# A change to a kernel

A Trainium2 kernel in Tile. Each change is traced through the code before it is run; then its result is given, and at the end why.

## The inputs

From the reference program:

~~~python
D_MODEL = 1024
BATCH = 1
SEQ = 1024
DEPTH = 2
CHUNK = 64
N_MIXERS = 2
N_RWKV = (DEPTH + 1) // 2
N_SSM = DEPTH // 2
RWKV_HEAD = 64
RWKV_HEADS = D_MODEL // RWKV_HEAD
DECAY_LORA = 64
AAA_LORA = 64
GATE_LORA = 160
GN_EPS = 64e-5
SSM_GROUP = 16
SSM_GROUPS = D_MODEL // SSM_GROUP
SSM_STATE = 64
D_FF = 4 * D_MODEL
DN_ALPHA = (2.0 * DEPTH) ** 0.25
DN_BETA = (8.0 * DEPTH) ** -0.25
LN_EPS = 1e-5
kernel_name = "rwkv7_s5_interleaved_deepnorm_trunk"
~~~

The reference program's inputs, by name, type and shape:

~~~text
x: float32 [1, 1024, 1024]
ln_g: float32 [4, 1024]
ln_b: float32 [4, 1024]
rw_mu: float32 [1, 6, 1024]
rw_w0: float32 [1, 1024]
rw_w1: float32 [1, 1024, 64]
rw_w2: float32 [1, 64, 1024]
rw_a0: float32 [1, 1024]
rw_a1: float32 [1, 1024, 64]
rw_a2: float32 [1, 64, 1024]
rw_g1: float32 [1, 1024, 160]
rw_g2: float32 [1, 160, 1024]
rw_k_k: float32 [1, 1024]
rw_k_a: float32 [1, 1024]
rw_r_k: float32 [1, 16, 64]
rw_wr: float32 [1, 1024, 1024]
rw_wk: float32 [1, 1024, 1024]
rw_wv: float32 [1, 1024, 1024]
rw_wo: float32 [1, 1024, 1024]
rw_lnx_g: float32 [1, 1024]
rw_lnx_b: float32 [1, 1024]
s5_a_re: float32 [1, 64, 64]
s5_a_im: float32 [1, 64, 64]
s5_log_dt: float32 [1, 64]
s5_b_re: float32 [1, 64, 64, 16]
s5_b_im: float32 [1, 64, 64, 16]
s5_c_re: float32 [1, 64, 16, 64]
s5_c_im: float32 [1, 64, 16, 64]
s5_d: float32 [1, 1024]
s5_w_glu: float32 [1, 1024, 2048]
mlp_w1: float32 [2, 1024, 4096]
mlp_w2: float32 [2, 4096, 1024]
~~~

## The kernel

This version passes the check below. Parts that the changes do not touch are left out, as marked.

~~~python
import math
from contextlib import ExitStack, contextmanager
import concourse.bass as bass
import concourse.tile as tile
from concourse import mybir
from concourse.masks import make_identity
F32 = mybir.dt.float32
F32R = mybir.dt.float32r
AF = mybir.ActivationFunctionType
ALU = mybir.AluOpType
AX = mybir.AxisListType
PSUM = bass.MemoryType.PSUM
DRAM = bass.MemoryType.DRAM
C = 1024
T = 1024
HT = 512
KT = 8
L = 64
KB2 = 2
INS1 = 12
INS2 = 13
VSH = (-1, 2, 2, 4, 64)
INS3 = 12
PACE = None
LN1R = -1
WO0R = 99000
S5R = 99500
LNG = (1, 3, 5)
LNT = (2, 5)
TB = 2
LN8R = 400000
MIXR = 100
W0B = 5
ARB = 5
GB = (2, 3, 4)
GV = True
AEN = (0, 0, 0, 0)
SEN = False
KBB = 2
KTB = 4
OB = 2
GTB = 1
LGB = 1
GWT = 'sq'
RK = (6000, 3000, 1000, 2500, 2000, 7000, 2600)
PB = 3
STB = 3
EB = (1, 1, 1, 1, (), 1)
GNG = (0, 0)
XM0 = False
G1L = True
WLG = (3, (), 0, 1)
STO = ()
STE = "scalar"
MIX0R = 1500
EVB = 4
LNU = (6,)
VM = ((0, 1, 3), (1, 3))
DECAY = math.exp(-0.5)
ALPHA = math.sqrt(2.0)
GN_EPS = 64e-5
LN_EPS = 1e-5
PV = ["mu0", "mu1", "mu2", "mu3", "mu4", "mu5", "w0", "a0", "k_k", "k_a", "r_k",
      "g0", "g1", "g2", "g3", "b0", "b1", "b2", "b3", "d"]
def trunk(ctx, tc, A):
    nc = tc.nc
    V, S, G, PE, SP = nc.vector, nc.scalar, nc.gpsimd, nc.tensor, nc.sync
    cp = ctx.enter_context(tc.tile_pool(name="cp", bufs=1))
    dr = ctx.enter_context(tc.tile_pool(name="dr", bufs=1, space=DRAM))
    wp = ctx.enter_context(tc.tile_pool(name="wp", bufs=3))
    ap = ctx.enter_context(tc.tile_pool(name="ap", bufs=1))
    tp = ctx.enter_context(tc.tile_pool(name="tp", bufs=2))
    pd = ctx.enter_context(tc.tile_pool(name="pd", bufs=3, space=PSUM))
    pl = ctx.enter_context(tc.tile_pool(name="pl", bufs=1, space=PSUM))
    pa = ctx.enter_context(tc.tile_pool(name="pa", bufs=2, space=PSUM))
    pc = ctx.enter_context(tc.tile_pool(name="pc", bufs=2, space=PSUM))
    @contextmanager
    def rank(base):
        keep = tc.cur_priority
        tc.cur_priority = base
        yield
        tc.cur_priority = keep
    kctx = ctx.enter_context(ExitStack())
    kp = kctx.enter_context(tc.tile_pool(name="kp", bufs=1))
    ident = cp.tile([128, 128], F32, name="ident")
    make_identity(nc, ident)
    pv = cp.tile([128, len(PV), KT], F32, name="pv")
    SP.dma_start(pv, A["pv"])
    pvh = kp.tile([128, 2, KT], F32, name="pvh")
    V.tensor_scalar(pvh, pv[:, 6:8], 0.5, None, op0=ALU.mult)
    kam = kp.tile([128, KT], F32, name="kam")
    V.tensor_scalar(kam, pv[:, PV.index("k_a")], -1.0, 1.0, op0=ALU.mult, op1=ALU.add)
    half = cp.tile([128, 1], F32, name="half")
    V.memset(half, 0.5)
    mum = kp.tile([128, 6, KT], F32, name="mum")
    V.tensor_scalar(mum, pv[:, 0:6], -1.0, 1.0, op0=ALU.mult, op1=ALU.add)
    def vec(n, k):
        i = PV.index(n)
        return pv[:, i, k : k + 1]
    ones_c = cp.tile([128, 128], F32, name="ones_c")
    V.memset(ones_c, 1.0 / C)
    hsel = kp.tile([128, 2], F32, name="hsel")
# ... lines 103 to 105 left out
    rksel = kp.tile([128, KT, 2], F32, name="rksel")
# ... lines 107 to 110 left out
    cmask = kp.tile([128, 8, L], F32, name="cmask")
    V.memset(cmask, 1.0)
    V.memset(cmask[:, :, 0:1], 0.0)
    sel = cp.tile([128, 2, 64], F32, name="sel")
    V.tensor_copy(sel, ident.rearrange("p (n e) -> p e n", e=2))
    mhalf = cp.tile([128, 64], F32, name="mhalf")
    V.memset(mhalf, -0.5)
    esum = kp.tile([128, 8], F32, name="esum")
    V.tensor_reduce(esum, ident.rearrange("p (b u) -> p b u", u=16), axis=AX.X, op=ALU.add)
    emask = kp.tile([128, 2], F32, name="emask")
    V.tensor_reduce(emask, esum.rearrange("p (b e) -> p e b", e=2), axis=AX.X, op=ALU.add)
    amask = kp.tile([128, 1, 2, L], F32, name="amask")
    V.memset(amask, 1.0)
    for p0 in (0, 64):
        for j, base in ((0, -1), (1, 0)):
# ... lines 126 to 129 left out
            )
    def split(src, hi, lo, e=None):
        S.copy(hi, src)
        (e or V).tensor_sub(lo, src, hi.bitcast(F32))
    def turn(out, x, idt, upper):
        if upper:
            PE.matmul(out, x, idt, start=True, stop=True)
        else:
            PE.transpose(out, x, idt)
    nw = [0]
    low = {}
    def wload(src, kt, n, key=None):
        step = 512 // n
        out = []
        for k0 in range(0, kt, step):
            kept = low.get((key, k0)) if key else None
            raw = wp.tile([128, step, n], F32, tag="wraw", name="wraw", bufs=2)
            SP.dma_start(raw, src[:, k0 : k0 + step])
            hi = wp.tile([128, step, n], F32R, tag="whi", name="whi")
            lo = wp.tile([128, step, n], F32R, tag="wlo", name="wlo")
            nw[0] += 1
            if kept is not None:
                SP.dma_start(lo.bitcast(F32).rearrange("p k n -> p (k n)"), kept)
                S.copy(hi, raw)
            else:
                split(raw, hi, lo, G if nw[0] % WLG[0] in WLG[1] and WLG[2] <= nw[0] < WLG[3] else V)
                if key:
                    low[key, k0] = dr.tile([128, 512], F32, name=f"low{len(low)}")
                    SP.dma_start(low[key, k0], lo.bitcast(F32).rearrange("p k n -> p (k n)"))
            out += [(hi[:, k], lo[:, k]) for k in range(step)]
        return out
    def inorder(prods):
        for x, y in zip(prods, prods[1:]):
            tc.add_manual_dep(y.ins, x.ins.name, mybir.DependencyInfo(
                mybir.DependencyClass.NoSync, mybir.DependencyReason.DATA), reason="order")
    bulk, hops = [], []
    ST = getattr(nc, STE)
    def mmb(p, w, x, **kw):
        bulk.append((PE.matmul(p, w, x, **kw).ins, x.shape[-1]))
    def mm3(p, whi, wlo, xh, xl, first, last):
        mmb(p, whi, xh, start=first, stop=False)
        mmb(p, whi, xl, start=False, stop=False)
        mmb(p, wlo, xh, start=False, stop=last)
    def pace(first, pauses, step):
        at, lim = 0, []
        for m, names in enumerate(hops):
            at += first if m == 0 else pauses[m - 1]
            for nm in names:
                lim.append((at, nm))
                at += step[m]
        done, j = 0, -1
        for ins, n in bulk:
            while j + 1 < len(lim) and lim[j + 1][0] <= done:
                j += 1
            if j >= 0 and done < at:
                tc.add_manual_dep(ins, lim[j][1], mybir.DependencyInfo(
                    mybir.DependencyClass.NoSync, mybir.DependencyReason.DATA), reason="pace")
            done += n
    def dense(p, w, xs):
        n = len(xs)
        for k in range(n):
            mm3(p, w[k][0], w[k][1], xs[k][0], xs[k][1], k == 0, k == n - 1)
    def optile(H, hl):
        if H == 1:
            return sp.tile([128, HT], F32R, tag="oB" + hl, name="oB" + hl, bufs=8)
        return ap.tile([128, HT], F32R, tag="oA" + hl, name="oA" + hl, bufs=8)
    def operand(src, H=0, e=None):
        h, l = optile(H, "h"), optile(H, "l")
        split(src, h, l, e)
        return h, l
    def psd():
        return pd.tile([128, HT], F32, tag="d", name="d")
    names = ["r", "k", "sg", "a", "g", "y"]
    scr = {n: dr.tile([C, T], F32, name="s_" + n) for n in names}
    scr["v"] = dr.tile([T, C], F32, name="s_v")
    carry_p = kp.tile([128, 3], F32, name="carry_p")
    pick = kp.tile([128, 2, 128], F32, name="pick")
# ... lines 207 to 209 left out
    def rwkv_proj(H):
        t0 = H * HT
        xs = []
        def wraw(nm, k0):
            w = wp.tile([128, 4, 128], F32, tag="wraw", name="wsc", bufs=2)
            SP.dma_start(w, A[nm][:, k0 : k0 + 4])
            return w
        first = []
        for k in range(KT):
            t = ap.tile([128, HT + 1], F32, tag="xs", name="xs", bufs=8)
            if H == 0:
                V.memset(t[:, 0:1], 0.0)
                SP.dma_start(t[:, 1:], A["xT"][k * 128 : (k + 1) * 128, 0:HT])
                if k == 0:
                    first = [wraw("wa1", k0) for k0 in (0, 4)]
            else:
                SP.dma_start(t, A["xT"][k * 128 : (k + 1) * 128, t0 - 1 : t0 + HT])
            xs.append(t)
        def spare(tag, n, bufs, pool=kp):
            t = pool.tile([128, n, HT], F32R, tag=tag, name="oS", bufs=bufs)
            return [t[:, k] for k in range(n)]
        def spare0():
            t = spare("vsa", 2, 2) + spare("vsa", 2, 2)
            for _ in range(4):
                t += spare("kbt", 1, KTB)
            t += [stash[:, k, l] for k in (1, 2, 3) for l in range(2)]
            t += spare("o", 1, OB) + spare("o", 1, OB)
            return [(t[2 * k], t[2 * k + 1]) for k in range(KT)]
        def mixes(j, dst=None):
            for k in range(KT):
                m = tp.tile([128, HT], F32, tag="m", name="m")
# ... lines 241 to 243 left out
                else:
                    m2 = tp.tile([128, HT], F32, tag="ev", name="m2", bufs=EVB)
# ... lines 246 to 264 left out
        def scaled(nm, parts):
            p = psd()
            n = 128 // len(parts)
            for k0 in range(0, KT, 4):
# ... lines 269 to 272 left out
                hi = wp.tile([128, 4, 128], F32R, tag="whi", name="whi")
                lo = wp.tile([128, 4, 128], F32R, tag="wlo", name="wlo")
# ... lines 275 to 278 left out
        def shifted(nm, ci, js):
            p1 = scaled(nm, [mum[:, j] for j in js])
            p2 = scaled(nm, [pv[:, j] for j in js])
            e = tp.tile([128, HT], F32, tag="ev", name="e2", bufs=EVB)
            S.copy(e, p2)
            hd = tp.tile([128, HT], F32, tag="ev", name="hd", bufs=EVB)
# ... lines 285 to 291 left out
        def half_sigmoid(t):
            S.activation(t, t, AF.Identity, bias=half, scale=0.5)
        hd = shifted("wa1", 0, (1, 4))
        S.activation(hd[0:64], hd[0:64], AF.Tanh)
        if H == 0:
            stash = ap.tile([128, 2 * KB2, 2, HT], F32R, tag="q", name="stash", bufs=1)
# ... lines 298 to 302 left out
        def gate_c():
            p = scaled("g1c", [mum[:, 5], pv[:, 5]])
            e = tp.tile([128, HT], F32, tag="ev", name="e2", bufs=EVB)
# ... lines 306 to 313 left out
            hd = tp.tile([128, HT], F32, tag="ev", name="hd", bufs=EVB)
# ... lines 315 to 319 left out
        def gate_a():
            hd = shifted("g1a", 1, (5,))
            S.activation(hd, hd, AF.Tanh, scale=0.5)
            half_sigmoid(hd)
            split(hd, *gx)
        for f in ((gate_a, gate_c) if G1L else (gate_c, gate_a)):
            f()
        def store_out(out, n, e):
            (ST if out in STO else SP).dma_start(scr[out][n * 128 : (n + 1) * 128, t0 : t0 + HT], e)
        w2, wg = [None], [None, None]
        def rates(n):
# ... lines 331 to 337 left out
            for j, out in ((0, "sg"), (1, "a")):
                e = tp.tile([128, HT], F32, tag="ev", name="ev", bufs=EVB)
# ... lines 340 to 342 left out
        def gate(n):
            if n % 4 == 0:
                wg[0] = wload(A["g2a"][:, n // 4], 4, 128, f"g2a{n}")
                rawb = wp.tile([128, 512], F32, tag="wraw", name="w2raw", bufs=2)
                SP.dma_start(rawb, A["g2b"][:, n * 128 : n * 128 + 512])
                wg[1] = wp.tile([128, 512], F32R, tag="whi", name="w2st")
# ... lines 349 to 354 left out
            e = tp.tile([128, HT], F32, tag="ev", name="ev", bufs=EVB)
            S.copy(e, p)
            store_out("g", n, e)
        def square(wn, out, xm, n):
            p = psd()
            w = [x for k0 in (0, 4) for x in wload(A[wn][n][:, k0 : k0 + 4], 4, 128, f"{wn}{n}-{k0}")]
            dense(p, w, xm)
            e = tp.tile([128, HT], F32, tag="ev", name="ev", bufs=EVB)
            S.copy(e, p)
            store_out(out, n, e)
        def squares(wn, out, xm, n):
            pp = [psd(), psd()]
            for k0 in (0, 4):
                ws = [wload(A[wn][n + j][:, k0 : k0 + 4], 4, 128, f"{wn}{n + j}-{k0}") for j in range(2)]
                for k in range(4):
                    for j in range(2):
                        mm3(pp[j], *ws[j][k], *xm[k0 + k], k0 + k == 0, k0 + k == KT - 1)
            for j in range(2):
                e = tp.tile([128, HT], F32, tag="ev", name="ev", bufs=EVB)
                S.copy(e, pp[j])
                store_out(out, n + j, e)
# ... lines 376 to 407 left out
        for cb in range(4):
# ... lines 409 to 421 left out
            for h in range(2):
                e = tp.tile([128, 2, 256], F32, tag="ev", name="evv", bufs=EVB)
# ... lines 424 to 430 left out
    NC, NP = 4, 4
# ... lines 432 to 436 left out
    def elem(m):
        D = Unit()
        D.m, D.H, D.q, D.t0 = m, m // 4, m % 2, (m // 2) * 256
        D.KB, D.AR, D.o, D.vsa = [], [], {}, {}
        D.bo = kp.tile([128, NC, NP], F32, tag="bo", name="bo", bufs=3)
        D.PL = kp.tile([128, NC, NP], F32, tag="PL", name="PL", bufs=3)
        for j in range(2):
            n0 = 4 * D.q + 2 * j
            ld = {}
            for nm in ("k", "sg", "a", "r"):
                t = kp.tile([128, 512], F32, tag="ld" + nm, name="ld" + nm, bufs=EB[3] if nm in EB[4] else 1)
# ... lines 448 to 451 left out
            def v3(t):
                return t.rearrange("p (c l) -> p c l", l=L)
            def per(i):
                return slice(256 * i, 256 * i + 256)
            def ci(t):
                return t[:, :, 2 * j : 2 * j + 2].rearrange("p c i -> p i c")
            sq = kp.tile([128, HT], F32, tag="sq", name="sq", bufs=EB[0])
            kk = kp.tile([128, HT], F32, tag="kk", name="kk", bufs=EB[1])
# ... lines 460 to 462 left out
            ps = pa.tile([128, HT], F32, tag="a", name="pss")
            for tt in range(4):
                PE.matmul(ps[:, tt * 2 : tt * 2 + 2], sq[:, tt * 128 : (tt + 1) * 128], hsel, start=True, stop=True)
            rn = kp.tile([128, 8], F32, tag="rn", name="rn", bufs=2)
# ... lines 467 to 470 left out
            pn = pa.tile([128, HT], F32, tag="a", name="pn")
# ... lines 472 to 475 left out
            E = kp.tile([128, 8, L + 1], F32, tag="E", name="E", bufs=EB[5])
# ... lines 477 to 480 left out
            kf = kp.tile([128, HT], F32, tag="kf", name="kf", bufs=EB[2])
# ... lines 482 to 485 left out
            ar = kp.tile([128, 8, 2, L], F32, tag="AR", name="AR", bufs=ARB)
            kb = kp.tile([128, 8, 2, L], F32, tag="KB", name="KB", bufs=KBB)
# ... lines 488 to 495 left out
            pb = pa.tile([128, HT], F32, tag="a", name="pb")
# ... lines 497 to 505 left out
    def amat(D):
        shp = [128, 2, NC, NP, 2, L]
        if D.m in (1, 3, 5):
            at = ap.tile(shp, F32, tag="q", name="AT2", bufs=1)
        else:
            at = kp.tile(shp, F32, tag="AT", name="AT", bufs=1)
        D.at = at
        for j in range(2):
            for c2 in range(2):
                pp = [pa.tile([128, 2, 2, 128], F32, tag="a", name="pA") for h in range(2)]
# ... lines 516 to 527 left out
    def kbtrans(D):
        D.kbt = {}
        for j in range(2):
            for c2 in range(2):
                p = pc.tile([128, 2, 2, 128], F32, tag="c", name="pT")
                for cc in range(2):
                    for i in range(2):
                        PE.transpose(p[:, cc, i], D.KB[j][:, 4 * i + 2 * c2 + cc].rearrange("p j l -> p (j l)"), ident)
                t = kp.tile([128, 2, 2, 128], F32, tag="kbt", name="kbt", bufs=KTB)
                S.copy(t, p)
                D.kbt[j, c2] = t
    def invert(D):
        at = D.at
        xa = kp.tile([128, 32, 32], F32, tag="xa", name="xa", bufs=1)
        x1 = kp.tile([128, 2, 16, 32], F32, tag="x1", name="x1", bufs=1)
        tmp = x1[:, 0].rearrange("p u j -> p (u j)")
        blk = x1[:, 1]
        xh = pl.tile([128, HT], F32, tag="l", name="xh")
        xv = xh.rearrange("p (t j) -> p t j", t=32)
        xt = kp.tile([128, 16, L], F32, tag="XT", name="XT", bufs=2)
# ... lines 548 to 568 left out
        pv1 = pl2 = pl.tile([128, HT], F32, tag="l", name="pv1").rearrange("p (u j) -> p u j", u=16)
# ... lines 570 to 591 left out
    def pct(name):
        return pc.tile([128, HT], F32, tag="c", name=name)[:, 0:256].rearrange("p (i v) -> p i v", i=NP)
    def chain(D, half):
        q, AR, at, xt = D.q, D.AR, D.at, D.xt
        if half == 0:
            hops.append([])
        vsa = kp.tile([128, 2, 2, NP, 64], F32, tag="vsa", name="vsa", bufs=2)
# ... lines 599 to 604 left out
        if st is None:
            st = kp.tile([128, NP, 64], F32, tag="st", name="st", bufs=STB)
            V.memset(st, 0.0)
        o = kp.tile([128, 2, NP, 64], F32, tag="o", name="o", bufs=OB)
        for cl in range(2):
            c = 2 * half + cl
            hop = []
            def arc(i, k):
                return AR[i // 2][:, 4 * (i % 2) + c, k]
# ... lines 614 to 618 left out
            R = o[:, cl]
# ... lines 620 to 629 left out
            stn = kp.tile([128, NP, 64], F32, tag="st", name="st", bufs=STB)
# ... lines 631 to 643 left out
    def gnorm(D, half):
        def gwt(shape, name):
            if D.m < 4:
                return tp.tile(shape, F32, tag="la", name=name, bufs=2)
            return kp.tile(shape, F32, tag=GWT, name=name, bufs=1)
# ... lines 649 to 652 left out
        sm = kp.tile([128, 8], F32, tag="sm", name="sm", bufs=2)
        V.tensor_reduce(sm, og, axis=AX.X, op=ALU.add)
# ... lines 655 to 658 left out
        vr = kp.tile([128, 8], F32, tag="sm", name="vr", bufs=2)
        V.tensor_reduce(vr, sq, axis=AX.X, op=ALU.add)
# ... lines 661 to 664 left out
        if half == 0:
            D.lg = kp.tile([128, 2, 256], F32, tag="lg", name="lg", bufs=LGB)
# ... lines 667 to 681 left out
        gt = kp.tile([128, NP, 128], F32, tag="gt", name="gt", bufs=GTB)
        SP.dma_start(gt, scr["g"][rows, t0 : t0 + 128].rearrange("(i p) t -> p i t", p=128))
        p = pc.tile([128, HT], F32, tag="c", name="py").rearrange("p (u h c l) -> p u h c l", u=2, h=2, c=2)
# ... lines 685 to 688 left out
        SP.dma_start(scr["y"][rows, t0 : t0 + 128].rearrange("(i p) t -> p i t", p=128), gt)
    def run(gen):
        for _ in gen:
            pass
# ... lines 693 to 704 left out
        last = None
# ... lines 706 to 744 left out
    def htile(H):
        if H == 0:
            return ap.tile([128, HT + 1], F32, tag="xs", name="hA", bufs=8)[:, 0:HT]
        return sp.tile([128, HT], F32, tag="hB", name="hB", bufs=8)
    def layer_norm(h, gi, H, split_out=True):
        g, b = f"g{gi}", f"b{gi}"
        def lt(name, tag="la"):
            return tp.tile([128, HT], F32, tag=tag, name=name, bufs=2)
        def plt(name):
            return pl.tile([128, HT], F32, tag="l", name=name)
        a, b2 = lt("sa"), lt("sb")
        G.tensor_add(a, h[0], h[1])
        G.tensor_add(a, a, h[2])
        V.tensor_add(b2, h[3], h[4])
        for t in h[5:7]:
            V.tensor_add(b2, b2, t)
        V.tensor_add(b2, b2, h[7])
        V.tensor_add(a, a, b2)
        pm = plt("pm")
        PE.matmul(pm, ones_c, a, start=True, stop=True)
        for t in h:
            V.tensor_sub(t, t, pm)
        sa = [lt("sq0"), lt("sq1")]
        for k, t in enumerate(h):
            if k < 2:
                S.activation(sa[k], t, AF.Square)
            else:
                q = lt("sq", "m")
                S.activation(q, t, AF.Square)
                (G if k % 2 else V).tensor_add(sa[k % 2], sa[k % 2], q)
        V.tensor_add(sa[0], sa[0], sa[1])
        pq = plt("pq")
        for t in range(4):
            PE.matmul(pq[:, t : t + 1], sa[0][:, t * 128 : (t + 1) * 128], ones_c[:, 0:1], start=True, stop=True)
        rs = tp.tile([128, 4], F32, tag="rs", name="rs")
        V.tensor_scalar(rs, pq[:, 0:4], LN_EPS, None, op0=ALU.add)
        G.tensor_tensor(rs, rs, mhalf[:, 0:4], op=ALU.pow)
        rb = lt("rb").rearrange("p (t n) -> p t n", t=4)
        S.copy(rb, rs.unsqueeze(2).broadcast_to([128, 4, 128]))
        pr = plt("pr")
        for t in range(4):
            PE.transpose(pr[:, t * 128 : (t + 1) * 128], rb[:, t], ident)
        ops = []
        for k, t in enumerate(h):
            V.tensor_mul(t, t, pr)
            S.activation(t, t, AF.Identity, bias=vec(b, k), scale=vec(g, k))
            if split_out:
                ops.append(operand(t, H, G if k in LNG else V))
        return ops
    def last_norm(h, gi, c):
        g, b = f"g{gi}", f"b{gi}"
        HW = HT // 2
        cs = slice(HW * c, HW * c + HW)
        hc = [t[:, cs] for t in h]
        ab = tp.tile([128, 2, HW], F32, tag="la", name="sab", bufs=2)
        a, b2 = ab[:, 0], ab[:, 1]
        G.tensor_add(a, hc[0], hc[1])
        G.tensor_add(a, a, hc[2])
        V.tensor_add(b2, hc[3], hc[4])
        V.tensor_add(b2, b2, hc[5])
        pm = pl.tile([128, HT], F32, tag="l", name="pm")[:, 0:HW]
        parts = [a, b2, hc[6], hc[7]]
        for k, x in enumerate(parts):
            PE.matmul(pm, ones_c, x, start=k == 0, stop=k == 3)
        sab = tp.tile([128, 2, HW], F32, tag="la", name="sq01", bufs=2)
        for k, t in enumerate(hc):
            V.tensor_sub(t, t, pm)
            if k < 2:
                S.activation(sab[:, k], t, AF.Square)
            else:
                q = tp.tile([128, HT], F32, tag="m", name="sq")[:, 0:HW]
                S.activation(q, t, AF.Square)
                (G if k in LNT else V).tensor_add(sab[:, int(k in LNT)], sab[:, int(k in LNT)], q)
        pq = pl.tile([128, HT], F32, tag="l", name="pq")
        for t in range(2):
            for j in range(2):
                PE.matmul(pq[:, t : t + 1], sab[:, j, t * 128 : (t + 1) * 128], ones_c[:, 0:1], start=j == 0, stop=j == 1)
        rs = tp.tile([128, 4], F32, tag="rs", name="rs")[:, 0:2]
        V.tensor_scalar(rs, pq[:, 0:2], LN_EPS, None, op0=ALU.add)
        G.tensor_tensor(rs, rs, mhalf[:, 0:2], op=ALU.pow)
        rb = tp.tile([128, 4, 128], F32, tag="la", name="rb", bufs=2)
        S.copy(rb[:, 0:2], rs.unsqueeze(2).broadcast_to([128, 2, 128]))
        pr = pl.tile([128, HT], F32, tag="l", name="pr")
        for j in range(2):
            PE.transpose(pr[:, j * 128 : (j + 1) * 128], rb[:, j], ident)
        for k, t in enumerate(hc):
            V.tensor_mul(t, t, pr[:, 0:HW])
            if k in LNU:
                G.tensor_scalar(t, t, vec(g, k), vec(b, k), op0=ALU.mult, op1=ALU.add)
            else:
                S.activation(t, t, AF.Identity, bias=vec(b, k), scale=vec(g, k))
            SP.dma_start(A["out"][k * 128 : (k + 1) * 128, HT + HW * c : HT + HW * c + HW], t)
    def yload(H):
        ys = []
        for k in range(KT):
            y = tp.tile([128, HT], F32, tag="m", name="yl")
            SP.dma_start(y, scr["y"][k * 128 : (k + 1) * 128, H * HT : (H + 1) * HT])
            ys.append(operand(y, H))
        return ys
    def wo(H):
        t0 = H * HT
        ys = yload(H)
        hs = []
        for n in range(KT):
            p = psd()
            dense(p, wload(A["wo"][n], KT, 128), ys)
            h = htile(H)
            SP.dma_start(h, A["xT"][n * 128 : (n + 1) * 128, t0 : t0 + HT])
            V.scalar_tensor_tensor(h, h, ALPHA, p, op0=ALU.mult, op1=ALU.add)
            hs.append(h)
        return hs
    def mlp(i, H, h, xo):
        nb = 32 // KB2
        nw = 512 // KB2
        qs = {}
        def up(b):
            qs[b] = []
            for n in range(KB2):
                p = psd()
                dense(p, wload(A["mw1"][i, b * KB2 + n], KT, 128), xo)
                r = tp.tile([128, HT], F32, tag="ev", name="rl", bufs=EVB)
                S.activation(r, p, AF.Relu)
                G.tensor_mul(r, r, r)
                qt = qbuf[:, n + KB2 * (b % 2)]
                split(r, qt[:, 0], qt[:, 1])
                qs[b].append((qt[:, 0], qt[:, 1]))
        def down(b, cs=slice(0, HT)):
            for n2 in range(C // nw):
                w = wload(A["mw2"][i, b, n2], KB2, nw)
                for n in range(nw // 128):
                    p = psd()[:, cs]
                    dense(p, [(x[:, n * 128 : (n + 1) * 128], y[:, n * 128 : (n + 1) * 128]) for x, y in w],
                          [(x[:, cs], y[:, cs]) for x, y in qs[b]])
                    z = h[n2 * (nw // 128) + n][:, cs]
                    if b == 0:
                        V.scalar_tensor_tensor(z, z, ALPHA, p, op0=ALU.mult, op1=ALU.add)
                    else:
                        V.tensor_add(z, z, p)
        up(0)
        last = TB if i == 1 and H == 1 else 0
        for b in range(nb - last):
            if b + 1 < nb:
                up(b + 1)
            down(b)
            yield
        if last:
            for b in range(nb - last + 1, nb):
                up(b)
            for c in range(2):
                for b in range(nb - last, nb):
                    down(b, slice(256 * c, 256 * c + 256))
                yield
    def glu(H, h):
        ys = yload(H)
        for n in range(KT):
            p1, p2 = psd(), psd()
            dense(p2, wload(A["glu"][KT + n], KT, 128), ys)
            s = tp.tile([128, HT], F32, tag="ev", name="sgl", bufs=EVB)
            S.activation(s, p2, AF.Tanh, scale=0.5)
            G.tensor_scalar(s, s, 0.5, 0.5, op0=ALU.mult, op1=ALU.add)
            dense(p1, wload(A["glu"][n], KT, 128), ys)
            V.tensor_mul(s, s, p1)
            V.scalar_tensor_tensor(h[n], h[n], ALPHA, s, op0=ALU.mult, op1=ALU.add)
    SL = 8
    NSC = HT // SL
    tT = dr.tile([KT, 128, 2, 4, 128], F32, name="tT")
    tB = dr.tile([KT, 128, 4, 2, 128], F32, name="tB")
    tC = dr.tile([KT, 128, 4, 2, 128], F32, name="tC")
    def s5_tables():
        n = [0]
        def t32():
            n[0] += 1
            return pp.tile([128, 32], F32, name=f"q{n[0]}")
        pw = pp.tile([128, 2, 32, 9], F32, name="pw")
        dt, lr, li, mg, th, sn, cs, tq, tr = (t32() for _ in range(9))
        SP.dma_start(dt, A["s5ldt"])
        SP.dma_start(lr, A["s5are"])
# ... lines 922 to 927 left out
        MG = 12582912.0
        V.tensor_scalar(tq, th, 1.0 / (2 * math.pi), MG, op0=ALU.mult, op1=ALU.add)
        V.tensor_scalar(tq, tq, -MG, None, op0=ALU.add)
        c1 = 6.28125
        c2 = 0.0019350051879882812
        c3 = 2 * math.pi - c1 - c2
        for cc in (c1, c2, c3):
            V.scalar_tensor_tensor(th, tq, -cc, th, op0=ALU.mult, op1=ALU.add)
        V.tensor_scalar(th, th, 0.5, None, op0=ALU.mult)
        V.tensor_scalar(th, th, math.pi / 2, -math.pi / 2, op0=ALU.min, op1=ALU.max)
        S.activation(sn, th, AF.Sin)
        V.tensor_scalar(cs, th, -1.0, math.pi / 2, op0=ALU.mult, op1=ALU.add)
        V.tensor_scalar(cs, cs, math.pi, None, op0=ALU.min)
        S.activation(cs, cs, AF.Sin)
        V.tensor_mul(tq, sn, cs)
        V.tensor_mul(tr, sn, sn)
        V.tensor_scalar(tq, tq, 2.0, None, op0=ALU.mult)
        V.tensor_scalar(tr, tr, -2.0, 1.0, op0=ALU.mult, op1=ALU.add)
        V.memset(pw[:, 0, :, 0], 1.0)
        V.memset(pw[:, 1, :, 0], 0.0)
        V.tensor_mul(pw[:, 0, :, 1], mg, tr)
        V.tensor_mul(pw[:, 1, :, 1], mg, tq)
        for j in (1, 2, 4):
            sp_ = [128, 2, 32, j]
            w1, w2 = (pp.tile([128, 2, 32, 4], F32, tag=nm, name=nm, bufs=1)[:, :, :, 0:j] for nm in ("wx", "wy"))
# ... lines 953 to 957 left out
        for l in range(4):
# ... lines 959 to 962 left out
            else:
# ... lines 964 to 967 left out
                V.tensor_mul(im, re1, im1)
                V.tensor_scalar(im, im, 2.0, None, op0=ALU.mult)
            V.tensor_copy(aw[:, l, :, 1], re)
            V.tensor_scalar(bw[:, l, :, 0], im, -1.0, None, op0=ALU.mult)
        den, nr, cr, ci = mg, dt, cs, tr
        V.tensor_mul(den, lr, lr)
        V.tensor_mul(tq, li, li)
        V.tensor_add(den, den, tq)
        V.reciprocal(den, den)
        V.tensor_scalar(nr, pw[:, 0, :, 1], -1.0, None, op0=ALU.add)
        ni = pw[:, 1, :, 1]
        V.tensor_mul(cr, nr, lr)
# ... lines 980 to 986 left out
        kpads = [pp.tile([128, 4, 16, 16], F32, name=f"kpad{j}") for j in range(2)]
        for kpad in kpads:
            G.memset(kpad[:, :, 0:8], 0.0)
        bc = pp.tile([128, 2, 2, 32, 16], F32, name="bc")
# ... lines 991 to 993 left out
        bb, b2, c2 = (pp.tile([128, 2, 32, 16], F32, name=nm) for nm in ("bb", "b2", "c2"))
# ... lines 995 to 1004 left out
        c1 = bc[:, 1]
        S.mul(c1[:, 1], c1[:, 1], -1.0)
        for f in range(KT):
            gs = slice(4 * f, 4 * f + 4)
            kpad = kpads[f % 2]
            ca = pp.tile([128, 4, 2, 9, 16], F32, tag="ca", name="ca", bufs=1)
            bp = pp.tile([128, 4, 2, 8, 16], F32, tag="bp", name="bp", bufs=1)
            def expand(dst, x, y, npow):
                S.copy(dst[:, :, :, 0], x[:, :, gs].rearrange("p r g c -> p g r c"))
                w = pp.tile([128, 4, 2, 8, 16], F32, tag="tw", name="tw", bufs=1)[:, :, :, 0 : npow - 1]
                sh4 = [128, 4, npow - 1, 16]
                pr_, pi_ = (pw[:, k, gs, 1:npow].unsqueeze(3).broadcast_to(sh4) for k in range(2))
                for ri in range(2):
                    V.tensor_mul(dst[:, :, ri, 1:], pr_, x[:, ri, gs].unsqueeze(2).broadcast_to(sh4))
                    V.tensor_mul(w[:, :, ri], pi_, y[:, ri, gs].unsqueeze(2).broadcast_to(sh4))
                V.tensor_add(dst[:, :, :, 1:], dst[:, :, :, 1:], w)
# ... lines 1021 to 1023 left out
            p = pa.tile([128, 4, 128], F32, tag="a", name="pk")
# ... lines 1025 to 1038 left out
            bs = pp.tile([128, 4, 2, 128], F32, tag="bs", name="bs", bufs=1)
            for hf in range(2):
                p = pa.tile([128, 2, 2, 128], F32, tag="a", name="pb2")
# ... lines 1042 to 1047 left out
    def s5(H, h):
        hb = s5p.tile([128, 32, 2, NSC + 1], F32, tag="hb", name="hb", bufs=1)
# ... lines 1050 to 1054 left out
        for f2 in range(4):
            u1 = s5p.tile([128, 2, 8, 4, 16], F32, tag="u1", name="u1", bufs=2)
            for j in range(2):
                p = pa.tile([128, 4, 128], F32, tag="a", name="pu1")
                src = h[2 * f2 + j].rearrange("p (m s) -> p s m", s=4)
                for s in range(4):
                    PE.transpose(p[:, s], src[:, 3 - s], ident)
                S.copy(u1[:, j].rearrange("p g s c -> p s g c"), p.rearrange("p s (g c) -> p s g c", g=8))
            for j in range(2):
                f = 2 * f2 + j
                p = pc.tile([128, HT], F32, tag="c", name="pu2").rearrange("p (g n) -> p g n", g=8)
                for g in range(8):
                    for e in range(2):
                        PE.matmul(p[64 * (1 - e) : 64 * (1 - e) + 64, g], u1[:, j, g].rearrange("p s c -> p (s c)"),
                                  sel[:, e], start=True, stop=True)
                u = s5p.tile([128, 8, NSC], F32, tag="ug", name="ug", bufs=8)
                S.copy(u, p)
                ug.append(u)
                tb = s5p.tile([128, 4, 2, 128], F32, tag="tab", name="tb", bufs=4)
                SP.dma_start(tb, tB[f])
                p = pa.tile([128, 4, 2, NSC], F32, tag="a", name="pbu")
                for g2 in range(4):
                    for ri in range(2):
                        for par in range(2):
                            qs = slice(64 * par, 64 * par + 64)
                            PE.matmul(p[qs, g2, ri], tb[:, g2, ri, qs], u[:, 2 * g2 + par], start=True, stop=True)
                S.copy(hb[:, 4 * f : 4 * f + 4, :, 1:], p)
        def advance(dst, src, l):
            n = len(range(*dst.indices(NSC + 1)))
            for e, g0, g1 in ((V, 0, 16), (G, 16, 32)) if n > 16 else ((V, 0, 32),):
                shp = [128, g1 - g0, 2, n]
                t1, t2 = (s5p.tile([128, 1024], F32, tag="u1", name=nm, bufs=2)[:, 0 : (g1 - g0) * 2 * n].rearrange(
                    "p (g r n) -> p g r n", g=g1 - g0, r=2) for nm in ("t1", "t2"))
                x = hb[:, g0:g1, :, src]
                e.tensor_mul(t1, x, aw[:, l, g0:g1].unsqueeze(3).broadcast_to(shp))
                for ri in range(2):
                    e.tensor_mul(t2[:, :, ri], x[:, :, 1 - ri],
                                 bw[:, l, g0:g1, ri : ri + 1].broadcast_to([128, g1 - g0, n]))
                e.tensor_add(t1, t1, t2)
                y = hb[:, g0:g1, :, dst]
                e.tensor_add(y, y, t1)
        for l in range(3):
            d = 1 << l
            advance(slice(2 * d, NSC + 1, 2 * d), slice(d, NSC, 2 * d), l)
        for c in range(8, NSC + 1, 8):
            advance(slice(c, c + 1), slice(c - 8, c - 7), 3)
        for l in (2, 1, 0):
            d = 1 << l
            advance(slice(d, NSC, 2 * d), slice(0, NSC - d, 2 * d), l)
        if H == 0:
            carry[0] = sp.tile([128, 32, 2], F32, tag="cy", name="cy", bufs=1)
            V.tensor_copy(carry[0], hb[:, :, :, NSC])
        for f2 in range(4):
            y1 = s5p.tile([128, SL, 4, 2, 16], F32, tag="u1", name="y1", bufs=2)
            tabs = []
            for f in (2 * f2, 2 * f2 + 1):
                tt = s5p.tile([128, 2, 512], F32, tag="tab", name="tt", bufs=4)
                SP.dma_start(tt, tT[f].rearrange("p two g n -> p two (g n)"))
                tcm = s5p.tile([128, 4, 2, 128], F32, tag="tab", name="tcm", bufs=4)
                SP.dma_start(tcm, tC[f])
                tabs.append((f, tt.rearrange("p two (g n) -> p two g n", g=4), tcm))
            pp = [r.tile([128, HT], F32, tag=t, name="py").rearrange("p (g n) -> p g n", g=4)
                  for r, t in ((pc, "c"), (pa, "a"))]
            for g2 in range(4):
                for par in range(2):
                    for j, (f, tv, tcm) in enumerate(tabs):
                        PE.matmul(pp[par][64 * j : 64 * j + 64, g2], ug[f][:, 2 * g2 + par], tv[:, par, g2],
                                  start=g2 == 0, stop=False, skip_group_check=True)
            prods = []
            for g2 in range(4):
                for ri in range(2):
                    for j, (f, tv, tcm) in enumerate(tabs):
                        for par in range(2):
                            qs = slice(64 * par, 64 * par + 64)
                            prods.append(PE.matmul(pp[par][64 * j : 64 * j + 64, g2], hb[qs, 4 * f + g2, ri, 0:NSC],
                                                   tcm[qs, g2, ri], start=False, stop=ri == 1, skip_group_check=True))
            inorder(prods)
            for par in range(2):
                S.copy(y1[:, :, :, par].rearrange("p t g c -> p g t c"), pp[par].rearrange("p g (t c) -> p g t c", t=SL))
            for j in range(2):
                f = 2 * f2 + j
                js = slice(64 * j, 64 * j + 64)
                p = pl.tile([128, HT], F32, tag="l", name="pyt").rearrange("p (t n) -> p t n", t=SL)
                for t in range(SL):
                    PE.transpose(p[:, t], y1[js, t].rearrange("p g r c -> p (g r c)"), ident[js, js])
                y = s5p.tile([128, HT], F32, tag="yg", name="yg", bufs=1)
                V.scalar_tensor_tensor(y.rearrange("p (c t) -> p t c", t=SL), h[f].rearrange("p (c t) -> p t c", t=SL),
                                       vec("d", f), p, op0=ALU.mult, op1=ALU.add)
                S.activation(y, y, AF.Gelu_apprx_tanh)
                SP.dma_start(scr["y"][f * 128 : (f + 1) * 128, H * HT : (H + 1) * HT], y)
    def store(H, h):
        for k in range(KT):
            SP.dma_start(A["out"][k * 128 : (k + 1) * 128, H * HT : (H + 1) * HT], h[k])
    core()
    kctx.close()
    sp = ctx.enter_context(tc.tile_pool(name="sp", bufs=1))
    aw = sp.tile([128, 4, 32, 2], F32, name="aw")
    bw = sp.tile([128, 4, 32, 2], F32, name="bw")
    qbuf = ap.tile([128, 2 * KB2, 2, HT], F32R, tag="q", name="qbuf", bufs=1)
    tc.cur_priority = 200000
    hA, xo = first_out
    ma = mlp(0, 0, hA, xo)
    for _ in range(INS1):
        next(ma)
    hB = wo(1)
    with rank(99000):
        xoB = layer_norm(hB, 0, 1)
    run(ma)
    with tc.tile_pool(name="pp", bufs=1) as pp:
        with rank(S5R):
            s5_tables()
    s5p = ctx.enter_context(tc.tile_pool(name="s5p", bufs=1))
    with rank(99000):
        layer_norm(hA, 1, 0, False)
    with rank(99300):
        s5(0, hA)
    mb = mlp(0, 1, hB, xoB)
    for _ in range(INS3):
        next(mb)
    glu(0, hA)
    with rank(99000):
        xo = layer_norm(hA, 2, 0)
    run(mb)
    with rank(99000):
        layer_norm(hB, 1, 1, False)
    with rank(99400):
        s5(1, hB)
    ma = mlp(1, 0, hA, xo)
    for _ in range(INS2):
        next(ma)
    glu(1, hB)
    with rank(99000):
        xoB = layer_norm(hB, 2, 1)
    run(ma)
    with rank(99000):
        layer_norm(hA, 3, 0, False)
    store(0, hA)
    mb = mlp(1, 1, hB, xoB)
    for _ in range(32 // KB2 - TB + 1):
        next(mb)
    with rank(LN8R):
        last_norm(hB, 3, 0)
    run(mb)
    with rank(99000):
        last_norm(hB, 3, 1)
    if PACE:
        pace(*PACE)
def layout(inp):
# ... lines 1203 to 1209 left out
    lnx = np.stack([g["rw_lnx_g"][0], g["rw_lnx_b"][0]])
    def blocks(w, n, kt=KT):
        return w.reshape(kt, 128, w.shape[1] // n, n).transpose(2, 1, 0, 3)
    for nm in ("wr", "wk"):
        out[nm] = blocks(g["rw_" + nm][0], 128)
    def gperm(w):
        return w.reshape(-1, 2, 2, 2, 2, 64)[:, :, :, :, ::-1].transpose(0, 1, 2, 4, 3, 5).reshape(-1, C)
    out["wo"] = blocks(gperm(g["rw_wo"][0].T).T, 128)
    def hperm(w):
        return w.reshape(-1, 2, 4, 2, 64).transpose(0, 1, 3, 2, 4).reshape(-1, C)
    out["lnx"] = hperm(lnx)
    out["wv"] = blocks(hperm(g["rw_wv"][0]), 256)
    out["wa1"] = blocks(np.concatenate([g["rw_w1"][0], g["rw_a1"][0]], 1), 128)[0]
    w = g["rw_g1"][0]
    out["g1a"] = blocks(w[:, :128], 128)[0]
    out["g1c"] = blocks(np.concatenate([w[:, 128:]] * 4, 1), 128)[0]
    out["wa2"] = np.concatenate([g["rw_w2"][0], g["rw_a2"][0]], 0).reshape(128, 2, 4, 128)
    w = gperm(g["rw_g2"][0])
    out["g2a"] = w[:128].reshape(128, 2, 4, 128)
    out["g2b"] = np.concatenate([w[128:]] * 4, 0)
    out["mw1"] = np.stack([blocks(w, 128) for w in g["mlp_w1"]])
    nw = 512 // KB2
    out["mw2"] = g["mlp_w2"].reshape(2, 32 // KB2, KB2, 128, C // nw, nw).transpose(0, 1, 4, 3, 2, 5)
    out["glu"] = blocks(g["s5_w_glu"][0], 128)
    def states(a):
        return a.reshape((32, 2, 64) + a.shape[2:]).transpose((1, 2, 0) + tuple(range(3, a.ndim + 1))).reshape((128, 32) + a.shape[2:])
# ... lines 1236 to 1242 left out
def kernel(**inputs):
# ... lines 1244 to 1246 left out
    arrays = {f"in_{n}_dram": a for n, a in layout(inputs).items()}
    nc = bacc.Bacc("TRN2", target_bir_lowering=False, num_devices=1)
    aps = {n[3:-5]: nc.dram_tensor(n, a.shape, mybir.dt.from_np(a.dtype), kind="ExternalInput").ap()
           for n, a in arrays.items()}
    aps["out"] = nc.dram_tensor("out_0_dram", (C, T), F32, kind="ExternalOutput").ap()
    with tile.TileContext(nc, schedule_with_timeline_sim=True) as tc, ExitStack() as ctx:
        trunk(ctx, tc, aps)
    r = run_bass_kernel_spmd(nc, [arrays], core_ids=[0])
    return np.ascontiguousarray(r.results[0]["out_0_dram"].T)[None]
~~~

## The check

Each version is built for the chip and then run in the instruction-level simulator with its race detector on. The run must end, and the outputs must be finite and agree with the reference within bounds. A version can fail by a data race, a semaphore race, a deadlock, NaN or inf, wrong values, a read of memory that it has not written, or a refusal by the build. The simulator fills memory that was never written with NaN and refuses most reads of bytes that still belong to an earlier tile. Tile gives a tile its slot at its first write; tiles of one tag take their slots in the order in which the code first writes them, while other ready work may be reordered; a deadlock over slots is found when the kernel is built. The race detector takes semaphore waits and drains, with what follows from them, as order. Queue order serves between TensorE's matmuls and transposes, except in the row-tile case below; on another engine it does not order a compute instruction's write after an earlier compute instruction's read, whatever the distance. It also counts as data races, when nothing orders them, two engines on one PSUM bank and 32-partition quadrant, reads included; two matmuls from different row tiles of one tiling mode into one bank and quadrant; and two Pool instructions in which different Q7 cores both read or both write the same 16 partitions, the cores being counted from each operand's start partition. A wait on an engine's compute instruction covers its earlier compute instructions. Most reads of SBUF or PSUM bytes last written under another tensor's name are refused, padding included.

## Change 1, to the kernel above

~~~diff
--- before.py
+++ after.py
@@ -28,6 +28,7 @@
 LNG = (1, 3, 5)
 LNT = (2, 5)
 TB = 2
+JB = 3
 LN8R = 400000
 MIXR = 100
 W0B = 5
@@ -853,8 +854,7 @@
             V.scalar_tensor_tensor(h, h, ALPHA, p, op0=ALU.mult, op1=ALU.add)
             hs.append(h)
         return hs
-    def mlp(i, H, h, xo):
-        nb = 32 // KB2
+    def blocks(i, h, xo, qbuf):
         nw = 512 // KB2
         qs = {}
         def up(b):
@@ -868,7 +868,7 @@
                 qt = qbuf[:, n + KB2 * (b % 2)]
                 split(r, qt[:, 0], qt[:, 1])
                 qs[b].append((qt[:, 0], qt[:, 1]))
-        def down(b, cs=slice(0, HT)):
+        def down(b, first=False, cs=slice(0, HT)):
             for n2 in range(C // nw):
                 w = wload(A["mw2"][i, b, n2], KB2, nw)
                 for n in range(nw // 128):
@@ -876,24 +876,95 @@
                     dense(p, [(x[:, n * 128 : (n + 1) * 128], y[:, n * 128 : (n + 1) * 128]) for x, y in w],
                           [(x[:, cs], y[:, cs]) for x, y in qs[b]])
                     z = h[n2 * (nw // 128) + n][:, cs]
-                    if b == 0:
+                    if first:
                         V.scalar_tensor_tensor(z, z, ALPHA, p, op0=ALU.mult, op1=ALU.add)
                     else:
                         V.tensor_add(z, z, p)
+        return up, down
+    def mlp(i, h, xo, qbuf):
+        nb = 32 // KB2
+        up, down = blocks(i, h, xo, qbuf)
         up(0)
-        last = TB if i == 1 and H == 1 else 0
-        for b in range(nb - last):
+        for b in range(nb):
             if b + 1 < nb:
                 up(b + 1)
-            down(b)
+            down(b, b == 0)
             yield
-        if last:
-            for b in range(nb - last + 1, nb):
-                up(b)
-            for c in range(2):
-                for b in range(nb - last, nb):
-                    down(b, slice(256 * c, 256 * c + 256))
-                yield
+    def both(i, hP, hQ, P, Q, tops, first):
+        nw = 512 // KB2
+        P1, P2, Q2 = P[0:4], P[4:8], Q[4:8]
+        T1, T2, T3, T4 = tops
+        qs = {}
+        def raw(pool, tag, f, k0):
+            t = pool.tile([128, 4, 128], F32, tag=tag, name="raw", bufs=2)
+            SP.dma_start(t, A["mw1"][i, f][:, k0 : k0 + 4])
+            return t
+        def weights(t):
+            hi = wp.tile([128, 4, 128], F32R, tag="whi", name="whi")
+            lo = wp.tile([128, 4, 128], F32R, tag="wlo", name="wlo")
+            split(t, hi, lo)
+            return hi, lo
+        def product(p, t, xs, add=False):
+            hi, lo = weights(t)
+            for k in range(4):
+                for j, (w, x) in enumerate(((hi, xs[k][0]), (hi, xs[k][1]), (lo, xs[k][0]))):
+                    PE.matmul(p, w[:, k], x, start=not add and k + j == 0, stop=k == 3 and j == 2, skip_group_check=True)
+        def ev(name):
+            return tp.tile([128, HT], F32, tag="ev", name=name, bufs=EVB)
+        def power(dst, x):
+            S.activation(dst, x, AF.Relu)
+            G.tensor_mul(dst, dst, dst)
+            qh, ql = (jp.tile([128, HT], F32R, tag=nm, name=nm, bufs=6) for nm in ("qh", "ql"))
+            split(dst, qh, ql)
+            return qh, ql
+        def up(b):
+            f1, f2 = 2 * b, 2 * b + 1
+            r11, r12 = raw(wp, "wraw", f1, 0), raw(wp, "wraw", f1, 4)
+            r21, r22 = raw(tp, "m", f2, 0), raw(tp, "m", f2, 4)
+            s1, s2 = (tp.tile([128, 4, 128], F32, tag="la", name=nm, bufs=2) for nm in ("s1", "s2"))
+            G.tensor_add(s1, r21, r22)
+            G.tensor_sub(s2, s1, r11)
+            pa_ = psd()
+            product(pa_, r11, P1)
+            m1 = ev("m1")
+            S.copy(m1, pa_)
+            pb_ = psd()
+            product(pb_, s2, T2)
+            V.tensor_add(m1, pb_, m1)
+            product(pa_, r12, P2, True)
+            r = ev("rl")
+            c1 = power(r, pa_)
+            G.tensor_sub(r21, r11, r21)
+            pc_ = psd()
+            product(pc_, r21, T3)
+            u3 = ev("u3")
+            V.tensor_add(u3, pc_, m1)
+            pd_ = psd()
+            product(pd_, s1, T1)
+            m5 = ev("m5")
+            S.copy(m5, pd_)
+            G.tensor_sub(s2, r12, s2)
+            pe_ = psd()
+            product(pe_, r22, T4)
+            G.tensor_add(m5, m5, u3)
+            V.tensor_sub(u3, u3, pe_)
+            product(pd_, s2, Q2, True)
+            V.tensor_add(m1, pd_, m1)
+            c2, c4, c3 = power(u3, u3), power(m5, m5), power(m1, m1)
+            qs[b] = (c1, c2), (c3, c4)
+        def down(b):
+            for n2 in range(C // nw):
+                w = wload(A["mw2"][i, b, n2], KB2, nw)
+                for n in range(nw // 128):
+                    for h, q, fresh in ((hP, qs[b][0], b == first), (hQ, qs[b][1], False)):
+                        p = psd()
+                        dense(p, [(x[:, n * 128 : (n + 1) * 128], y[:, n * 128 : (n + 1) * 128]) for x, y in w], q)
+                        z = h[n2 * (nw // 128) + n]
+                        if fresh:
+                            V.scalar_tensor_tensor(z, z, ALPHA, p, op0=ALU.mult, op1=ALU.add)
+                        else:
+                            V.tensor_add(z, z, p)
+        return up, down
     def glu(H, h):
         ys = yload(H)
         for n in range(KT):
@@ -1150,10 +1221,13 @@
     sp = ctx.enter_context(tc.tile_pool(name="sp", bufs=1))
     aw = sp.tile([128, 4, 32, 2], F32, name="aw")
     bw = sp.tile([128, 4, 32, 2], F32, name="bw")
-    qbuf = ap.tile([128, 2 * KB2, 2, HT], F32R, tag="q", name="qbuf", bufs=1)
+    def qtile():
+        return ap.tile([128, 2 * KB2, 2, HT], F32R, tag="q", name="qbuf", bufs=1)
+    NB = 32 // KB2
     tc.cur_priority = 200000
+    qbuf = qtile()
     hA, xo = first_out
-    ma = mlp(0, 0, hA, xo)
+    ma = mlp(0, hA, xo, qbuf)
     for _ in range(INS1):
         next(ma)
     hB = wo(1)
@@ -1163,38 +1237,80 @@
     with tc.tile_pool(name="pp", bufs=1) as pp:
         with rank(S5R):
             s5_tables()
-    s5p = ctx.enter_context(tc.tile_pool(name="s5p", bufs=1))
+    sctx = ctx.enter_context(ExitStack())
+    s5p = sctx.enter_context(tc.tile_pool(name="s5p", bufs=1))
     with rank(99000):
         layer_norm(hA, 1, 0, False)
     with rank(99300):
         s5(0, hA)
-    mb = mlp(0, 1, hB, xoB)
-    for _ in range(INS3):
-        next(mb)
-    glu(0, hA)
-    with rank(99000):
-        xo = layer_norm(hA, 2, 0)
-    run(mb)
+    run(mlp(0, hB, xoB, qbuf))
     with rank(99000):
         layer_norm(hB, 1, 1, False)
     with rank(99400):
         s5(1, hB)
-    ma = mlp(1, 0, hA, xo)
-    for _ in range(INS2):
-        next(ma)
+    sctx.close()
+    jp = ctx.enter_context(tc.tile_pool(name="jp", bufs=1))
+    glu(0, hA)
+    with rank(99000):
+        xo = layer_norm(hA, 2, 0)
+    t3 = []
+    for k in range(4):
+        t = jp.tile([128, HT], F32, tag="qh", name="t3", bufs=6)
+        G.tensor_sub(t, hA[k + 4], hA[k])
+        t3.append(t)
     glu(1, hB)
     with rank(99000):
         xoB = layer_norm(hB, 2, 1)
-    run(ma)
+    ua, da = blocks(1, hA, xo, qbuf)
+    ua(0)
+    for b in range(JB - 1):
+        ua(b + 1)
+        da(b, b == 0)
+    tops = [[], [], [], []]
+    t3b = qtile()
+    with rank(99100):
+        for k in range(4):
+            a = tp.tile([128, HT], F32, tag="m", name="ta")
+            V.tensor_sub(a, xo[k][0].bitcast(F32), hB[k])
+            V.tensor_add(a, a, xo[k][1].bitcast(F32))
+            d = [jp.tile([128, HT], F32R, tag="t1", name="t1", bufs=8) for _ in range(2)]
+            split(a, *d)
+            tops[0].append(d)
+            a = tp.tile([128, HT], F32, tag="m", name="tb")
+            G.tensor_add(a, t3[k], hB[k])
+            d = [jp.tile([128, HT], F32R, tag="t2", name="t2", bufs=8) for _ in range(2)]
+            split(a, *d)
+            tops[1].append(d)
+            G.tensor_sub(a, a, hB[k + 4])
+            tops[3].append(operand(a))
+        for k in range(4):
+            d = t3b[:, k, 0], t3b[:, k, 1]
+            split(t3[k], *d)
+            tops[2].append(d)
+    uj, dj = both(1, hB, hA, xoB, xo, tops, JB)
+    uj(JB)
+    da(JB - 1, JB == 1)
+    for b in range(JB + 1, NB):
+        uj(b)
+        dj(b - 1)
+    qbuf = qtile()
+    ub, db = blocks(1, hB, xoB, qbuf)
+    ub(0)
+    dj(NB - 1)
     with rank(99000):
         layer_norm(hA, 3, 0, False)
     store(0, hA)
-    mb = mlp(1, 1, hB, xoB)
-    for _ in range(32 // KB2 - TB + 1):
-        next(mb)
-    with rank(LN8R):
-        last_norm(hB, 3, 0)
-    run(mb)
+    for b in range(JB - TB):
+        ub(b + 1)
+        db(b)
+    for b in range(JB - TB + 1, JB):
+        ub(b)
+    for c in range(2):
+        for b in range(JB - TB, JB):
+            db(b, False, slice(256 * c, 256 * c + 256))
+        if c == 0:
+            with rank(LN8R):
+                last_norm(hB, 3, 0)
     with rank(99000):
         last_norm(hB, 3, 1)
     if PACE:
~~~

### Trace

1. The diff, hunk by hunk.
   - `JB = 3` is a new constant.
   - `mlp` is split into `blocks(i, h, xo, qbuf)` and a generator. `down` takes `first` and `cs`; tags wraw, whi, wlo, d, ev and the tile qbuf are as before.
   - `both` is new: seven products per pair of feature blocks. It uses tags wraw, m, la, whi, wlo, ev, d, and qh/ql in the new pool `jp`.
   - `qtile()` makes tiles of tag "q" (pool `ap`, bufs=1): first qbuf, then `t3b`, then a new qbuf.
   - `s5p` goes into `sctx`, closed before `jp` opens (qh, ql 6 each; t1, t2 8 each). `glu(0, hA)` and its norm move after `s5(1, hB)`.
   - The tail runs `ua/da` for blocks 0 to 2 of hA, then `uj/dj` for 3 to 15 of both, then `ub/db` for 0 to 2 of hB with the column-split last norm.

2. Algebra. Let A11=r11, A12=r12, A21=r21, A22=r22, B11,B21=hB halves, B12,B22=hA halves. s1=A21+A22, s2=s1-A11, s3=A11-A21, s4=A12-s2. T1=B12-B11, T3=B22-B12, T2=T3+B11, T4=T2-B21. C11 is M1+M2 in `pa_`; m1 is M1+M6; u3 adds M7; m5 is M5+u3, which is C22; u3-M4 is C21; `V.tensor_add(m1, pd_, m1)` gives C12 because pd_ holds M5+M3. `qs[b] = (c1, c2), (c3, c4)` assigns the first pair to hB and the second to hA. Correct.

3. Is hA stale in T1? `da(0, True)` overwrites hA, so T1 uses `xo[k][0].bitcast(F32)` plus the low part, while t3 is formed before any `da`. hB stays untouched until `dj(3)`, whose fresh branch applies ALPHA. hA gets its ALPHA in `da(0, True)`. Values close.

4. Space. jp: (6+6+8+8) × 2048 = 57344 bytes. The closed s5p: hb 32·2·65·4 = 16640, u1 8192, ug 16384, tab 16384, yg 2048, total 59648. The new pool fits where the old one stood. PSUM pools are unchanged; psd stays at three banks.

5. Does `operand(a)` for T4 collide with xo? It takes oAh/oAl, eight slots full with xo. It needs xo[0..3] released. Their readers are ua(0..2) and the T1 lines of the same k, all earlier in the code; `both` reads only `Q[4:8]`. ua(2) needs none of T4, m or t1. Closes.

6. Engine legality. G ops in `both` touch SBUF tiles only (r11, r12, r21, r22, s1, s2, m5, u3, dst). PSUM is read by V and S, at most one PSUM input each: `V.tensor_add(m1, pb_, m1)`, `V.tensor_sub(u3, u3, pe_)`. That satisfies the Trainium skill's PSUM page, which bars GpSimd and allows a VectorE instruction one PSUM tensor input. `pa_` and `pd_` each take a second product (`add=True`, no start flag) after others have run, but each is its own bank, so no start flag clears another's bits.

7. Tag "q", bufs=1, at the join. `ua, da = blocks(1, hA, xo, qbuf)`; the loop over `range(JB - 1)` runs b=0: ua(1), da(0); b=1: ua(2), da(1). So qs[2] sits in qbuf slots 0 and 1, still unread. Then `t3b = qtile()`, whose first write is `split(t3[0], *d)`. Next `uj(JB)`, and only then `da(JB - 1, JB == 1)`, that is da(2), whose matmuls read qs[2] from qbuf.
   With one slot, t3b gets it only after qbuf is released, after its last accessor, da(2). So: split into t3b waits on da(2). Can da(2) run ahead of uj(3)?

8. First try, through whi (bufs=3). uj(3) makes seven whi tiles: r11, s2, r12, r21 (T3), s1, r22, s2. The fourth is held by the T3 product, but the fifth and sixth could be freed by their products and leave slots free. By itself whi does not prove a block.

9. Through psd, tag "d". A tile takes its slot at first write, and tiles of the tag are first written in code order. uj(3) makes pa_, pb_, pc_, pd_, pe_. The first write of pc_ is `product(pc_, r21, T3)`, with T3 = `tops[2]`, which are slices of t3b. That matmul needs the split of step 7. pd_ and pe_ come after pc_, and da(2)'s `p = psd()[:, cs]` tiles come after pe_. So da(2)'s first matmul cannot be emitted before pc_ is first written. This corrects step 8's opening for the fifth and sixth whi too: the s1 product cannot start before pc_.
   Cycle: da(2) matmul → (tag d order) pc_ → T3 data in t3b → (slot q) release of qbuf → da(2) matmul.

10. Can anything break it? The rank 99100 only raises priority, and the scheduler may move other ready work, but da(2)'s psd tile cannot overtake pc_. The slot q has no second buffer. JB=3 gives `range(2)`, so da(2) is not called in the loop. Every earlier piece (t3, T1, T2, T4) finishes and does not free qbuf. No runtime value enters.

11. The later turnover: `qbuf = qtile()` then `ub(0)` then `dj(NB - 1)`. t3b's last reader is uj(15), before ub(0), and dj(15) reads qh/ql, not q. No cycle here. After it, db(0) comes after ub(1), db(1) and db(2) are split in two column halves; the blocks 0 to 2 add up for hB, each once.

12. qh, bufs=6: t3 takes four, c1 and c2 the other two, c4 needs t3 released by the split into t3b. This hangs on the same split but da(2) does not use qh, so it adds nothing new.

13. Lines left out (s5_tables, the bodies of core) do not touch the join. The arithmetic and the space hold, but the order of `split` into t3b, `uj(JB)` and `da(JB - 1)` closes a cycle over slot q and tag d on any schedule. It is expected to be found when the slots are allotted in the build, before any value or race can appear: a deadlock.

Verdict before the run: it deadlocks (chance of passing: 6 in 100).

### Result

The version deadlocked.

~~~text
DeadlockException: Deadlock detected!
Tile qbuf_19888 (needed by I-19961, InstTensorCopy from kernel.py::133) is waiting for a slot of tag 'q' of pool 'ap' (bufs=1); all of that tag's slots are held by qbuf_9515.
Tile wraw_20179 (needed by I-20180, InstDMACopy from kernel.py::148) is waiting for a slot of tag 'wraw' (without tag= or offset=, a tile's tag is its name) of pool 'wp' (bufs=2); all of that tag's slots are held by wraw_20135, wraw_20157.
Tile whi_20100 (needed by I-20102, InstTensorCopy from kernel.py::133) is waiting for a slot of tag 'whi' (without tag= or offset=, a tile's tag is its name) of pool 'wp' (bufs=3); all of that tag's slots are held by whi_20043, whi_20062, whi_20082.
Tile raw_20545 (needed by I-20546, InstDMACopy from kernel.py::900) is waiting for a slot of tag 'm' of pool 'tp' (bufs=2); all of that tag's slots are held by raw_20227, raw_20229.
If the tiles on a line above must be live at the same time, raise bufs= for their tag or give some of them another tag.
  line 1368, in kernel: with tile.TileContext(nc, schedule_with_timeline_sim=True) as tc, ExitStack() as ctx:
~~~

## Trying a fix

Steps 7 and 9 found it: `qbuf_19888` is `t3b`, blocked at I-19961 by `qbuf_9515`, which `da(2)` must still read; `whi_20043` is the T3 product and `wraw_20179` belongs to `da(2)`. A repair must issue `da(JB - 1, ...)` before `t3b` is written.

~~~diff
--- before.py
+++ after.py
@@ -1267,4 +1267,5 @@
         ua(b + 1)
         da(b, b == 0)
+    da(JB - 1, JB == 1)
     tops = [[], [], [], []]
     t3b = qtile()
@@ -1290,5 +1291,4 @@
     uj, dj = both(1, hB, hA, xoB, xo, tops, JB)
     uj(JB)
-    da(JB - 1, JB == 1)
     for b in range(JB + 1, NB):
         uj(b)
~~~

With `da(2)` first, its PSUM and weight tiles no longer stand behind `pc_`, so qbuf is released and `t3b` can be filled. T1 reads xo, and t3 is older, so the changed hA harms nothing. The remaining risk is six qh slots against eight tiles in two pairs: c4 of `uj(4)` waits for `dj(3)`, which needs no ev or qh slot of its own. That order closes, so passing is likely. Chance of passing: 85 in 100.

The patched version passed the check.

The run confirms that with `da(JB - 1, JB == 1)` ahead of `t3b = qtile()` the slots can be allotted, and that the check's bounds, race and memory tests hold; the patched version was not run on a chip. It cures the fault. The try's "must" is too strict: the message offers a higher `bufs=` or another tag, and by the slot rule a `da(2)` that stands after the `tops` lines but before `uj(JB)` would already break this cycle. The patch gives up the code order in which `uj(JB)` preceded the last hA block, and puts that block ahead of the `tops` lines too. `JB == 1` was not tried.

## Why change 1 failed

The rule is the check's: a tile takes its slot at its first write, and tiles of one tag are first written in code order. When all slots of a tag are held, a new tile of the tag waits for the last use of a tile that holds one, here `da(2)`. That use must not need a tile that stands, on another tag, behind one whose first write needs the new tile's data, as `pc_` does on `d`. A tile that needs that data, directly or through such an order, only to be released blocks later tiles of its tag once the slots run out, as the three held `whi` tiles do here. Before the change `qbuf` was one tile made once, and nothing after it asked for tag "q".

On a chip. The build stops while the instructions are being ordered, so no program exists and nothing reaches a chip.

The trace in hindsight. Steps 7 and 9 hold and decide it. The message prints no wait on "d"; it prints the same order through whi. Step 8 is wrong that the fifth and sixth whi could be freed by their products: `whi_20062` (s1) and `whi_20082` (r22) are held with `whi_20043`, because their products write `pd_` and `pe_`, which come after `pc_`. Step 9 corrects it. Recounted: 28 × 2048 = 57344 bytes for `jp`, 59648 for the printed tiles of the old `s5p`; a left-out line could only raise the latter, so the fit holds. The patched version keeps the algebra of step 2, the pools of step 4, the oA reuse of step 5 and the second q turnover of step 11, and it passed, so those doubts close.

To carry over. When a new tile is given a tag whose slots are all held, find the last use of the tile whose slot it must take. On each other tag that this use needs, here `wraw`, `whi`, `wlo` and `d`, look at the tiles that stand before it in the code: none may need the new tile's data for its first write, and those that need it only to be released must leave a slot free.
